# A change to a kernel

A Trainium2 kernel in Tile. Each change is traced through the code before it is run; then its result is given, and at the end why.

## The inputs

From the reference program:

~~~python
D_MODEL = 1024
BATCH = 1
SEQ = 512
DEPTH = 1
GRID_W = 64
CTX_LEN = 256
N_DA_HEADS = 4
DA_HEAD_DIM = 64
DA_V_DIM = 2 * DA_HEAD_DIM
QK_WIDTH = N_DA_HEADS * 2 * DA_HEAD_DIM
ATTN_WIDTH = N_DA_HEADS * DA_V_DIM
N_FOURIER_GROUPS = 4
FOURIER_GROUP_DIM = 128
FOURIER_WIDTH = N_FOURIER_GROUPS * FOURIER_GROUP_DIM
MIX_WIDTH = ATTN_WIDTH + FOURIER_WIDTH
IN_PROJ_WIDTH = 2 * QK_WIDTH + ATTN_WIDTH + FOURIER_WIDTH
ROPE_THETA = 10000.0
ROPE_AXIS_DIM = DA_HEAD_DIM // 2
Q_BLOCK = 128
N_GROUPS = 4
EXPERTS_PER_GROUP = 8
N_EXPERTS = N_GROUPS * EXPERTS_PER_GROUP
TOP_K = 2
D_EXPERT = 512
MOE_BLOCK = 128
N_MOD = 6
EPS = 1e-6
DEPTH_2 = 2
N_MIXERS = 2
N_A_LAYERS = (DEPTH_2 + 1) // 2
N_B_LAYERS = DEPTH_2 // 2
NORM_EPS = 1e-5
D_FF = 4 * D_MODEL
S5_WIDTH = D_MODEL
S5_GROUP = 16
S5_GROUPS = S5_WIDTH // S5_GROUP
S5_STATE = 64
S5_CHUNK = 128
S5_DT_MIN = 0.001
S5_DT_MAX = 0.1
M2_D_INNER = 2 * D_MODEL
M2_HEADDIM = 64
M2_HEADS = M2_D_INNER // M2_HEADDIM
M2_GROUPS = 4
def setup_inputs(seed=0):
    out = dict(first_inputs(seed))
    for name, value in second_inputs(seed + 1).items():
        if name != "x":
            out[name + "_2"] = value
    return out
def setup_inputs(seed=0):
    import zlib
    import numpy as np
    out = dict(_drawn_inputs(seed))
    spreads = {}
    factors = {'g_mix_norm': 8.0,
     'g_ffn_norm': 4.646,
     'lambda_q1': 8.0,
     'lambda_k1': 8.0,
     'lambda_q2': 2.842,
     'lambda_k2': 48.416,
     'g_subln': 8.0,
     'b_router_group': 8.0,
     'b_router_expert': 8.0,
     'g_final': 2.722,
     'norm_mix_g_2': 8.578,
     's5_lambda_re_2': 64.0,
     's5_lambda_im_2': 49.832,
     's5_log_dt_2': 58.072,
     's5_b_re_2': 64.0,
     's5_b_im_2': 64.0,
     's5_c_re_2': 64.0,
     's5_c_im_2': 64.0,
     's5_b_glu_2': 29.921,
     'm2_conv_b_2': 41.829,
     'm2_d_2': 200.0,
     'm2_norm_g_2': 28.311,
     'norm_mlp_g_2': 4.136}
    for name, (base, spread) in spreads.items():
        noise = np.random.default_rng([zlib.crc32(name.encode()), seed]).standard_normal(out[name].shape)
        drawn = base * np.exp(spread * noise) if base else spread * noise
        out[name] = jnp.asarray(drawn.astype(out[name].dtype))
    for name, factor in factors.items():
        out[name] = (out[name] * factor).astype(out[name].dtype)
    return out
~~~

## The kernel

This version passes the check below. Parts that the changes do not touch are left out, as marked.

~~~python
import math
from contextlib import ExitStack
import numpy as np
import concourse.bass as bass
import concourse.tile as tile
from concourse import mybir
F32 = mybir.dt.float32
F32R = mybir.dt.float32r
BF = mybir.dt.bfloat16
I32 = mybir.dt.int32
AF = mybir.ActivationFunctionType
ALU = mybir.AluOpType
# ... lines 13 to 15 left out
ADD, SUB, MUL, MAX, MIN = ALU.add, ALU.subtract, ALU.mult, ALU.max, ALU.min
EQ, GE, GT, LE, LT = ALU.is_equal, ALU.is_ge, ALU.is_gt, ALU.is_le, ALU.is_lt
D = 1024
# ... lines 19 to 21 left out
def const_tables():
# ... lines 23 to 36 left out
    axis, i, half = d // 32, d % 16, (d % 32) // 16
    ang = (pos[:, axis] * inv[i][None, :]).astype(f).astype(np.float64).T
    t["rope"] = np.stack([np.cos(ang), np.where(half == 0, -1.0, 1.0)[:, None] * np.sin(ang)], 1).astype(f)
# ... lines 40 to 46 left out
INPUTS = [
# ... lines 48 to 53 left out
    "m2_w_out_2", "final_norm_g_2",
# ... lines 55 to 59 left out
        self.t, self.at, self.o = t, {}, 0
    def tile(self, shape, dt, tag=None, name=None):
        n = int(np.prod(shape[1:]))
        if tag not in self.at:
            self.at[tag] = self.o
            self.o += n
            assert self.o <= self.t.shape[1]
        o = self.at[tag]
        v = self.t[0:shape[0], o:o + n]
        if dt != F32:
            v = v.bitcast(dt)
        if len(shape) == 2:
            return v
        nm = "abcd"[:len(shape) - 1]
        return v.rearrange("p (%s) -> p %s" % (" ".join(nm), " ".join(nm)), **dict(zip(nm, shape[1:])))
class Build:
# ... lines 76 to 79 left out
        self.line = self.pinned = None
# ... lines 81 to 91 left out
    def psum_s(self, shape=(128, 512), name="s"):
# ... lines 93 to 95 left out
    def raw(self, src, shape, name="w", q=None):
        w = self.rawp.tile(list(shape), F32, tag="raw", name=name)
# ... lines 98 to 109 left out
    def pin(self, i):
        if self.pinned:
            if self.line is not True:
# ... lines 113 to 122 left out
    def wunits(self, w2d, r0, c0, K=8, nc_=256, wp=None):
        kn = self.ucap // nc_
        for k0 in range(0, K, kn):
            n = min(kn, K - k0)
            r = r0 + k0 * 128
            src = w2d[r:r + n * 128, c0:c0 + nc_].rearrange("(k p) n -> p k n", p=128)
# ... lines 129 to 132 left out
    def gemm_T(self, w2d, r0, c0, rhs, n=512, K=8, nm=2, units=None):
        outs = [[self.psum(name="pt") for _ in range(nm)] for _ in rhs]
        units = units or list(self.wunits(w2d, r0, c0, K, nm * 128))
# ... lines 136 to 143 left out
    def gemm_halves(self, w2d, c0, outs, rhs):
        for k0 in (0, 4):
            units = list(self.wunits(w2d, k0 * 128, c0, 4, 256))
# ... lines 147 to 151 left out
    def gemm_tok(self, w2d, c0, lhs, npair, parts=((0, 8),)):
# ... lines 153 to 155 left out
        for r, K in parts:
            units = [(r // 128 + k, h, l) for k, h, l in self.wunits(w2d, r, c0, K, 256)]
# ... lines 158 to 163 left out
    def rsqrt_small(self, v, shape, pool, name):
        nc = self.nc
        T = lambda dt, n: pool.tile(list(shape), dt, tag=name + n, name=name + n)
# ... lines 167 to 235 left out
    def ada_two(self, w2d, n, pool):
        nc = self.nc
        w = pool.tile([128, 8, 512], F32, tag="w", name="adaw")
        for k0 in (0, 4):
            nc.sync.dma_start(w[:, k0:k0 + 4],
                              w2d[k0 * 128:(k0 + 4) * 128, n * 512:(n + 1) * 512].rearrange("(k p) n -> p k n", p=128))
        return w
    def ada_two_sum(self, w):
        nc = self.nc
        pt = self.psum_z(name="ada")
# ... lines 246 to 249 left out
        sb = self.tp.tile([128, 512], F32, tag="ada", name="adasb")
        nc.scalar.activation(sb, pt, AF.Copy)
        return sb
    def ada_cols(self, w2d, c, n):
        nc = self.nc
        acc = self.adap.tile([128, 512], F32, tag="acc", name="adaacc", bufs=2)
        for k in range(8):
            w = self.adap.tile([128, 512], F32, tag="w", name="adaw", bufs=3)
            nc.sync.dma_start(w, w2d[k * 128:(k + 1) * 128, n * 512:(n + 1) * 512])
            ck = self.sil[:, c * 16 + k:c * 16 + k + 1]
            if k == 0:
                nc.vector.tensor_scalar(acc, w, ck, None, op0=MUL)
            else:
                nc.vector.scalar_tensor_tensor(acc, w, ck, acc, op0=MUL, op1=ADD)
        return self.split(acc, (128, 512), self.adap, name="acc")
    def ada_list(self, items):
        nc = self.nc
        todo = []
        def total(acc, b, pt, dst, bias):
            for j in range(2):
                i = nc.tensor.matmul(pt, self.row1[:, 3 - b:7 - b], acc[j], start=(b == 0 and j == 0), stop=(b == 3 and j == 1),
# ... lines 271 to 280 left out
        for w2d, c, n0, dst, bias in items:
            pt = None
            for b in range(4):
                acc = self.ada_cols(w2d, c, n0 + b)
                if b == 0:
                    pt = self.psum_z((4, 512), name="ada")
                todo.append((acc, b, pt, dst, bias))
                yield
                if len(todo) == 2:
                    total(*todo.pop(0))
        for x in todo:
            total(*x)
    def ada_quads(self, items, tile, total):
        nc = self.nc
        for w2d, c, n0, nb, dst, bias in items:
            pt = self.psum_z(name="ada")
            for b in range(nb):
                for k0 in (0, 4):
                    for hf in range(2):
# ... lines 300 to 302 left out
                        nc.sync.dma_start(w, w2d[k0 * 128:(k0 + 4) * 128, c0:c0 + 256].rearrange("(k p) n -> p k n", p=128))
# ... lines 304 to 309 left out
            acc = total()
            nc.scalar.activation(acc, pt, AF.Copy)
            pc = self.psum_z((128, 4, 4), name="pac")
            for q in range(4):
                nc.tensor.matmul(pc[:, q], acc[:, q * 128:(q + 1) * 128], self.selc, start=True, stop=True,
# ... lines 315 to 321 left out
    def row_bcast(self, dst, col):
        nc = self.nc
        for k4 in range(2):
            pt = self.psum((128, 4, 128), name="prow")
            for k in range(4):
                nc.tensor.transpose(pt[:, k], col[:, 4 * k4 + k:4 * k4 + k + 1].to_broadcast([128, 128]), self.ident)
            nc.scalar.activation(dst[:, k4 * 512:(k4 + 1) * 512], pt.rearrange("p k q -> p (k q)"), AF.Copy)
    def pre(self):
        nc, a, tc = self.nc, self.a, self.tc
        wp = self.wp
# ... lines 332 to 334 left out
        mod = tp.tile([128, 16, 2], F32, tag="mod", name="mod")
# ... lines 336 to 363 left out
        def modulated(hf):
            for n in (hf, 2 + hf):
                sb = self.ada_two_sum(w[n])
                pt = self.pst.tile([128, 4, 2], F32, tag="t", name="pcol")
                for q in range(4):
                    nc.tensor.matmul(pt[:, q], sb[:, q * 128:(q + 1) * 128], self.selc[:, 0:2], start=True, stop=True,
                                     skip_group_check=True)
                nc.vector.tensor_tensor(mod[:, n * 4:n * 4 + 4], pt,
                                        self.col["bada"][:, n * 4:n * 4 + 4, None].to_broadcast([128, 4, 2]), op=ADD)
            f = slice(4 * hf, 4 * hf + 4)
            nc.vector.tensor_copy(sh[:, :, f], mod[:, 4 * hf:4 * hf + 4, :].rearrange("p k j -> p j k"))
            nc.vector.tensor_scalar(sc[:, :, f], mod[:, 8 + 4 * hf:12 + 4 * hf, :].rearrange("p k j -> p j k"), 1.0, None, op0=ADD)
            nc.vector.tensor_tensor(sc[:, :, f], sc[:, :, f], self.col["g_mix"][:, None, f].to_broadcast([128, 2, 4]), op=MUL)
# ... lines 377 to 417 left out
        at = self.pool(cx, "attn", 2, side="right")
# ... lines 419 to 435 left out
        with tc.high_priority(offset=-200):
# ... lines 437 to 470 left out
        for n in range(4):
            cs = slice(n * 256, n * 256 + 256)
            for t2, pt in enumerate(self.gemm_tok(w_out, n * 256, lhs, 2, ((512, 4), (0, 2)))):
                o = tp.tile([128, 2, 256], F32, tag="ada", name="o")
                nc.vector.tensor_tensor(o, pt, g1[:, None, cs].to_broadcast([128, 2, 256]), op=MUL)
# ... lines 476 to 478 left out
        pt = self.psum_z((16, 128), name="psp")
# ... lines 480 to 493 left out
        nc.vector.tensor_tensor(wrs, wr, sc2[:, :, None].to_broadcast([128, 8, 36]), op=MUL)
        pt = self.psum_z((128, 36), name="pct")
        for k in range(8):
            nc.tensor.matmul(pt, sh2[:, k:k + 1].to_broadcast([128, 128]), wr[:, k], start=(k == 0), stop=(k == 7))
        nc.vector.tensor_tensor(br, pt, br, op=ADD)
# ... lines 499 to 501 left out
        for n in range(4):
# ... lines 503 to 508 left out
            for t2 in range(2):
                ts_ = slice(2 * t2, 2 * t2 + 2)
                o = tp.tile([128, 2, 256], F32, tag="ada", name="o")
                nc.vector.tensor_tensor(o, pt[:, ts_], g1[:, None, cs].to_broadcast([128, 2, 256]), op=MUL)
# ... lines 513 to 530 left out
        for nm, c in (("lgg", slice(0, 4)), ("lge", slice(4, 36))):
            w = c.stop - c.start
            l = tp.tile([128, 4, w], F32, tag=nm, name=nm, bufs=1)
            nc.vector.tensor_tensor(l, plg[:, :, c], rs[:, :, None].to_broadcast([128, 4, w]), op=MUL)
            nc.vector.tensor_tensor(l, l, br[:, None, c].to_broadcast([128, 4, w]), op=ADD)
            lg.append(l)
# ... lines 537 to 555 left out
        self.side = self.ada_quads(ada0[1:], lambda: self.rawp.tile([128, 4, 256], F32, tag="raw", name="adaw"),
                                   lambda: self.nrm.tile([128, 512], F32, tag="sq", name="adaacc"))
        return mod0
    def fourier(self, hh, hl, tp):
        nc, a = self.nc, self.a
        tab = []
        for eo in range(2):
            tab.append(self.raw(a["dft_n"][:, eo].rearrange("p b c n -> p (b c) n"), (128, 4, 256), name="dft"))
        small = self.rawp.tile([128, 2, 512], F32, tag="raw", name="fsm")
# ... lines 565 to 615 left out
        self.at = tp
# ... lines 617 to 659 left out
    def attention(self, h, v, mix):
        nc, tp = self.nc, self.at
        q, kk = self.qq[h], self.kk[h]
        T = lambda n, sh: tp.tile(list(sh), F32, tag=n, name=n)
        on = T("on", [128, 4, 128])
# ... lines 665 to 707 left out
        pt = psT((128, 512), "pmix")
# ... lines 709 to 713 left out
    def exp_acc(self, x, shape, pool, name):
        nc = self.nc
        T = lambda n, dt=F32: pool.tile(list(shape), dt, tag=name + n, name=name + n)
# ... lines 717 to 736 left out
    def router(self, lg, tp):
        nc, a, g = self.nc, self.a, self.g
        tt, ts, stt, red = nc.vector.tensor_tensor, nc.vector.tensor_scalar, nc.vector.scalar_tensor_tensor, nc.vector.tensor_reduce
        T = lambda n, sh: tp.tile(list(sh), F32, tag="r_" + n, name="r_" + n)
        gm, gs, t1, io = T("gm", (128, 4, 1)), T("gs", (128, 4, 1)), T("t1", (128, 4, 4)), T("io", (128, 4, 32))
        gl, el = lg
        b4 = lambda x, n: x.to_broadcast([128, 4, n])
        iota32 = self.iota[:, None, 0:32].to_broadcast([128, 4, 32])
        iota4 = self.iota[:, None, 0:4].to_broadcast([128, 4, 4])
# ... lines 746 to 757 left out
        stt(mc[0], oh.rearrange("p t g -> p (t g)")[:, :, None].to_broadcast([128, 16, 8]), -3.0e38, mc[1], op0=MUL, op1=ADD)
# ... lines 759 to 775 left out
        for s in range(3):
            nc.tensor.matmul(pp[:, s + 1:4], self.ones_b, A[:, s:s + 1].to_broadcast([128, 3 - s, 32]), start=False,
# ... lines 778 to 798 left out
    def one_hot(self, oh, places):
        ne = oh.shape[2]
        self.nc.vector.tensor_tensor(oh, self.places[:, None, None, :].to_broadcast([128, 4, ne, 64]),
                                     places[:, :, :, None].to_broadcast([128, 4, ne, 64]), op=EQ)
# ... lines 803 to 816 left out
    def moe(self):
# ... lines 818 to 823 left out
        last = (id(wu), 1, 1)
        ahead = {last: part(wu, 1, 1, nc.gpsimd)}
        ahead.update({(id(w), kh, i): part(w, i, kh) for w in (wg, wu) for kh in range(2) for i in range(2)
                      if (id(w), kh, i) != last})
# ... lines 828 to 830 left out
        def part_d(e, hf, w=None):
            if w is None:
# ... lines 833 to 840 left out
        with ExitStack() as cx:
# ... lines 842 to 859 left out
            nxt = prepare(0)
# ... lines 861 to 867 left out
            for st in range(8):
                e0 = st * 4
                oh2, xg = nxt
                if st < 7:
                    nxt = prepare(st + 1)
                for pr in range(2):
                    eA = e0 + 2 * pr
                    so = pr * 128
                    quarters = [(nxt[1], nxt[0], 256, (k, k + 2)) for k in range(0, 8, 2)] if st < 7 else []
                    quarters = quarters[2 * pr:2 * pr + 2] if st else quarters[:4 * pr]
                    G, U = gu("G"), gu("U")
                    for w, pt in ((wg, G), (wu, U)):
                        for kh in range(2):
                            if eA == 0 and w is wg:
                                self.gather(xg, oh2, 256, (4 * kh, 4 * kh + 4))
                            ws = [part(w, eA + i, kh) if eA else ahead.pop((id(w), kh, i)) for i in range(2)]
# ... lines 884 to 891 left out
                            if (w is wg) and kh == 0:
# ... lines 893 to 910 left out
                    half = len(quarters) // 2
                    for q in quarters[:half]:
# ... lines 913 to 920 left out
                    for q in quarters[half:]:
# ... lines 922 to 928 left out
                    for kh in range(2):
                        ws = [ahead.pop((id(wd), kh, i)) if eA == 0 and (id(wd), kh, i) in ahead else
# ... lines 931 to 960 left out
    def moe_overflow(self, ws):
# ... lines 962 to 964 left out
        with ExitStack() as cx:
            op = self.pool(cx, "over", 1)
            T = lambda n, sh, dt=F32: op.tile(list(sh), dt, tag="o_" + n, name="o_" + n)
            w, on = T("w", (128, 32)), T("on", (128, 32))
            nb, cum, ni = self.plan
            cur, ei = T("cur", (128, 1)), T("ei", (128, 1), I32)
            ec, base = T("ec", (128, 1)), T("base", (128, 1))
            nc.vector.memset(cur, 0.0)
            n = nc.values_load(ni[0:1, 0:1], min_val=0, max_val=16)
            with tc.For_i(0, n, 1):
                ts(w, cum, cur, None, op0=LE)
# ... lines 976 to 981 left out
                tt(base, cur, base, op=SUB)
                ts(base, base, 1.0, 64.0, op0=ADD, op1=MUL)
                ts(base, base, 1.0, None, op0=ADD)
                ts(cur, cur, 1.0, None, op0=ADD)
                sel = T("sel", (128, 4, 32))
                pl, gt = T("pl", (128, 4, 1)), T("gt", (128, 4, 1))
                onb = on[:, None, :].to_broadcast([128, 4, 32])
# ... lines 989 to 994 left out
                tt(oh, self.iota[:, None, :].to_broadcast([128, 4, 64]), pl.to_broadcast([128, 4, 64]), op=EQ)
# ... lines 996 to 1043 left out
    def end_first(self, scale):
# ... lines 1045 to 1078 left out
        return sg, self.token_bcast(r[:, 1], self.psum_s), self.token_bcast(r[:, 0], self.psum_s)
    def mods2_list(self, layer, mod):
        return [(self.a["ada_w_2"][layer], 1, n, mod[:, n * 4:n * 4 + 16],
                 self.col["bada%d" % layer][:, n * 4:n * 4 + 16]) for n in (0, 4, 8)]
    def mods2_scale(self, layer, mod, o, nm):
        self.nc.vector.scalar_tensor_tensor(mod[:, o:o + 8], mod[:, o:o + 8], 1.0, self.col["%s%d" % (nm, layer)], op0=ADD, op1=MUL)
    def rstd(self, n, ts_=range(4)):
        nc, acc, pool = self.nc, self.acc, self.nrm
        ps = self.psum_s((128, len(ts_)), name="pss")
        for i, t in enumerate(ts_):
            nc.tensor.matmul(ps[:, i:i + 1], acc[:, t * 128:(t + 1) * 128], self.ones[:, 0:1], start=True, stop=True,
                             skip_group_check=True)
        v = pool.tile([128, len(ts_)], F32, tag="nv", name="nv")
        nc.vector.tensor_scalar(v, ps, 1.0 / n, 1e-5, op0=MUL, op1=ADD)
        return self.rsqrt_small(v, (128, len(ts_)), pool, "nr")
    def rstd_bcast(self, n, ts_=range(4)):
        return self.token_bcast(self.rstd(n, ts_), self.psum_s)
    def token_bcast(self, r, psum=None):
        bc = (psum or self.psum)(name="bc")
        for t in range(r.shape[1]):
            self.nc.tensor.transpose(bc[:, t * 128:(t + 1) * 128], r[:, t:t + 1].to_broadcast([128, 128]), self.ident)
        return bc
    def sumsq(self, src, k, c=slice(0, 512)):
        nc = self.nc
        if k == 0:
            if c.start == 0:
                self.acc = self.nrm.tile([128, 512], F32, tag="acc", name="acc", bufs=1)
            nc.scalar.activation(self.acc[:, c], src[:, c], AF.Square)
        else:
            sq = self.nrm.tile([128, 512], F32, tag="sq", name="sq")[:, c]
            nc.scalar.activation(sq, src[:, c], AF.Square)
            nc.vector.tensor_tensor(self.acc[:, c], self.acc[:, c], sq, op=ADD)
    def norm_view(self, scale, shift, view, bc):
        nc, x = self.nc, self.x
        hh, hl = self.B(dt=F32R, name="hh"), self.B(dt=F32R, name="hl")
        for k in range(8):
            t = self.nrm.tile([128, 512], F32, tag="sq", name="t")
            nc.vector.scalar_tensor_tensor(t, x[:, k], scale[:, k:k + 1], bc, op0=MUL, op1=MUL)
# ... lines 1117 to 1121 left out
    def norm_half(self, hh, hl, scale, shift, th, bc):
        nc, x = self.nc, self.x
        c = self.half(th)
        for k in range(8):
            t = self.nrm.tile([128, 512], F32, tag="sq", name="t")[:, c]
            nc.vector.scalar_tensor_tensor(t, x[:, k, c], scale[:, k:k + 1], bc, op0=MUL, op1=MUL)
            h, l = hh[:, k, c], hl[:, k, c]
            nc.scalar.activation(h, t, AF.Identity, bias=shift[:, k:k + 1])
            yield nc.vector.scalar_tensor_tensor(l, t, shift[:, k:k + 1], h.bitcast(F32), op0=ADD, op1=SUB)
    def half(self, th):
        return slice(256 * th, 256 * th + 256)
    def halves(self, w2d, r0, c0, rhs, w=128, nm=2, K=8):
        units = list(self.wunits(w2d, r0, c0, K, w * nm, self.bw))
        def f(th, outs, start):
            c = self.half(th)
            for m, o in enumerate(outs):
                ms = slice(w * m, w * m + w)
                for k, h, l in units:
                    i = self.mm3(o, (h[:, ms], l[:, ms]), [v[:, c] for v in rhs[k]], k == 0 and start[m], k == K - 1)
            return i
        return f
    def boundary(self, last, scale, shift, w2d, blocks):
        tc = self.tc
        self.at_k = {1: [3], 4: [0, 1, 3, 6]}
        hh, hl = self.B(dt=F32R, name="hh"), self.B(dt=F32R, name="hl")
        hx = [(hh[:, k], hl[:, k]) for k in range(8)]
        with ExitStack() as cx:
            self.bw = self.pool(cx, "bw", 6, side="right")
            rstd = lambda th: self.rstd_bcast(D, range(2 * th, 2 * th + 2))[:, 0:256]
            products, rest = last()
            for i, f in enumerate(products):
                rest[i](0, f(0))
            bc = rstd(0)
            ps = [f(1) for f in products]
            n = len(ps)
            for k, iv in enumerate(self.norm_half(hh, hl, scale, shift, 0, bc)):
                for i in range(n):
                    if k == (self.at_k[n][i]):
                        with tc.issue_after(iv.ins):
                            rest[i](1, ps[i])
            fs = [self.halves(w2d, 0, c0, hx, w, nm) for c0, w, nm, _ in blocks]
            outs = [[al((w, 512), name="pt") for _ in range(nm)] for _, w, nm, al in blocks]
            for th in range(2):
                for i, (f, os_) in enumerate(zip(fs, outs)):
                    ip = f(th, [o[:, self.half(th)] for o in os_], [th == 0] * len(os_))
                    if th == 0 and i == 0:
                        with tc.issue_after(ip.ins):
                            bc = rstd(1)
                if th == 0:
                    for _ in self.norm_half(hh, hl, scale, shift, 1, bc):
                        pass
        return hx, outs
    def mlp_first(self, layer, mod, last):
        return self.boundary(last, mod[:, 32:40], mod[:, 24:32], self.a["mlp_w1_2"][layer],
                             [(256 * u, 128, 2, self.psum) for u in range(2)])
    def mlp(self, layer, mod, pool, hx, first):
        nc, a, x = self.nc, self.a, self.x
        w1, w2 = a["mlp_w1_2"][layer], a["mlp_w2_2"][layer]
        for gq in range(8):
            ab = self.B((128, 2, 4, 512), F32R, name="ab")
            for u in range(2):
                if gq:
                    next(self.side, None)
                if gq:
                    (pts,) = self.gemm_T(w1, 0, gq * 512 + u * 256, [(hx, 512)])
                else:
                    pts = first[u]
                for m in range(2):
                    q = pool.tile([128, 512], F32, tag="t2", name="q")
                    r = pool.tile([128, 512], F32, tag="t2", name="r")
                    nc.scalar.activation(r, pts[m], AF.Relu)
                    nc.vector.tensor_tensor(q, r, r, op=MUL)
                    i = 2 * u + m
                    nc.scalar.activation(ab[:, 0, i], q, AF.Copy)
                    nc.vector.tensor_tensor(ab[:, 1, i], q, ab[:, 0, i].bitcast(F32), op=SUB)
            ax = [(ab[:, 0, k], ab[:, 1, k]) for k in range(4)]
            if gq == 7:
                return lambda: self.out_halves(w2, gq * 512, ax, mod[:, 40:48])
            for n in range(4):
                if gq:
                    next(self.side, None)
# ... lines 1203 to 1227 stand in the diff
        if last:
            self.sumsq(self.x[:, k], k, c)
    def finish(self, last):
        nc, x = self.nc, self.x
        o = self.B((128, 4, D), name="o")
        dst = self.out[0].rearrange("(t p) d -> p t d", p=128)
        for th in range(2):
            for f, g in zip(*last):
                g(th, f(th))
            c = self.half(th)
            for k in range(8):
                nc.vector.tensor_scalar(x[:, k, c], x[:, k, c], self.col["fin"][:, k:k + 1], None, op0=MUL)
            r = self.rstd(D, range(2 * th, 2 * th + 2))
            for t in range(2 * th, 2 * th + 2):
                for k4 in range(2):
                    pt = self.psum(name="pfin")
                    for k in range(4):
                        nc.tensor.transpose(pt[:, k * 128:(k + 1) * 128], x[:, k4 * 4 + k, t * 128:(t + 1) * 128], self.ident)
                    nc.scalar.activation(o[:, t, k4 * 512:(k4 + 1) * 512], pt, AF.Copy, scale=r[:, t - 2 * th:t - 2 * th + 1])
                nc.sync.dma_start(dst[:, t], o[:, t])
    def s5_tables(self, op, scr):
        nc, a = self.nc, self.a
        tt, ts, stt = nc.vector.tensor_tensor, nc.vector.tensor_scalar, nc.vector.scalar_tensor_tensor
        self.s5k = [self.dr.tile([8, 16, 15, 16], F32, name="s5k%d" % b) for b in range(8)]
        self.s5d = [[self.dr.tile([128, 1024], F32, name="s5d%d_0" % b), self.dr.tile([128, 1024], F32, name="s5d%d_1" % b),
                     self.dr.tile([128, 4, 256], F32, name="s5c%d" % b)] for b in range(8)]
        self.rho = self.g.tile([128, 64], F32, name="rho")
        Pw = [op.tile([128, 64, 8], F32, "s_P%d" % j) for j in range(2)]
        Qw = [op.tile([128, 64, 9], F32, "s_Q%d" % j) for j in range(2)]
        phc = op.tile([128, 6, 2, 32], F32, "s_phc")
        cf = op.tile([128, 2, 64], F32, "s_cf")
        self.s5_params(scr, Pw, Qw, phc, cf)
        z = scr.tile([8, 112], F32, "s_z")
        nc.vector.memset(z, 0.0)
        for b in range(8):
            nc.gpsimd.dma_start(self.s5k[b][:, :, 0:7, :].rearrange("g h q o -> g h (q o)"), z[:, None, :].to_broadcast([8, 16, 112]))
        return Pw, Qw, phc, cf
    def s5_params(self, sp, Pw, Qw, phc, cf):
        nc, a = self.nc, self.a
        tt, ts, stt = nc.vector.tensor_tensor, nc.vector.tensor_scalar, nc.vector.scalar_tensor_tensor
        T = lambda n, sh=(128, 64), dt=F32: sp.tile(list(sh), dt, tag="s_" + n, name="s_" + n)
        rows = T("rows", (64, 2, 2, 64))
        for i, nm in enumerate(("s5_lambda_re_2", "s5_lambda_im_2")):
            for d in range(2):
                nc.sync.dma_start(rows[:, i, d], a[nm][0])
        ldt = T("ldt")
        nc.sync.dma_start(ldt, bcast_rows(a["s5_log_dt_2"][0], 128))
        lr, li = T("lr"), T("li")
        for i, l in enumerate((lr, li)):
            pt = self.psum((128, 64), name="plam")
            nc.tensor.transpose(pt, rows[:, i].rearrange("g d p -> g (d p)"), self.ident[0:64, 0:64])
            nc.scalar.activation(l, pt, AF.Copy)
        dt, _ = self.exp_acc(ldt, (128, 64), sp, "s_e")
        al, th = T("al"), T("th")
        tt(al, lr, dt, op=MUL)
        tt(th, li, dt, op=MUL)
        er, em = self.exp_acc(al, (128, 64), sp, "s_e")
        k, r, r2, s, c = T("k"), T("r"), T("r2"), T("s"), T("c")
        ts(k, th, 1.0 / (2 * math.pi), 12582912.0, op0=MUL, op1=ADD)
        ts(k, k, 12582912.0, None, op0=SUB)
        p1 = 6.28125
        p2 = float(np.float32(2 * math.pi - p1))
        p2 = float(np.frombuffer((np.frombuffer(np.float32(p2).tobytes(), np.uint32) & np.uint32(0xFFFFF000)).tobytes(), np.float32)[0])
        p3 = 2 * math.pi - p1 - p2
        stt(r, k, -p1, th, op0=MUL, op1=ADD)
        stt(r, k, -p2, r, op0=MUL, op1=ADD)
        stt(r, k, -p3, r, op0=MUL, op1=ADD)
        ts(r, r, 0.5, None, op0=MUL)
        tt(r2, r, r, op=MUL)
        def poly(dst, cs):
            ts(dst, r2, cs[0], cs[1], op0=MUL, op1=ADD)
            for q in cs[2:]:
                tt(dst, dst, r2, op=MUL)
                ts(dst, dst, q, None, op0=ADD)
        f = math.factorial
        poly(s, [(-1) ** i / f(2 * i + 1) for i in range(6, 0, -1)])
        tt(s, s, r2, op=MUL)
        stt(s, s, 1.0, r, op0=ADD, op1=MUL)
        poly(c, [(-1) ** i / f(2 * i) for i in range(7, -1, -1)])
        sn, cm, cn = T("sn"), T("cm"), T("cn")
# ... lines 1308 to 1351 left out
        def powers(o, n):
            done = 1
            step = 0
            while done < n:
                cnt = min(done, n - done)
                so, do = slice(0, cnt), slice(done, done + cnt)
                wr, wi = [pw[:, step, j, :, None].to_broadcast([128, 64, cnt]) for j in range(2)]
# ... lines 1359 to 1375 left out
    def s5_blocks(self, sp, Pw, Qw, phc, cf):
# ... lines 1377 to 1380 left out
        for hb in range(16):
# ... lines 1382 to 1403 left out
            br, bi = [cf[:, j, None, gs, None].to_broadcast([128, 2, 4, 16]) for j in range(2)]
# ... lines 1405 to 1410 left out
            for dst, W, src, n in ((pbv, Pw, Bb, 8), (m3, Qw, Cd, 9)):
                w = [W[j][:, gs, :, None].to_broadcast([128, 4, n, 16]) for j in range(2)]
                x = [src[:, j, :, None, :].to_broadcast([128, 4, n, 16]) for j in range(2)]
# ... lines 1414 to 1425 left out
            tt(dd, dd, self.ident[0:16, None, 0:16].to_broadcast([16, 4, 16]), op=MUL)
# ... lines 1427 to 1438 left out
    def s5_phases(self, sp, phc, b2):
# ... lines 1440 to 1446 left out
        for lv in range(6):
            n = 1 << lv
            so, do = slice(0, n), slice(n, 2 * n)
            wr, wi = [phc[:, lv, j, gs, None].to_broadcast([128, 8, n]) for j in range(2)]
# ... lines 1451 to 1463 left out
    def s5(self, mod, pool, scale, bc, bcx):
# ... lines 1465 to 1468 left out
        hh, hl = self.norm_view(scale, mod[:, 0:8], view, bc)
# ... lines 1470 to 1476 left out
        T = lambda n, **k: pool.tile([128, 8, 64], F32, tag=k.pop("tag", n), name=n, **k)
        lo, hi = slice(0, 64), slice(64, 128)
        n1, n0 = slice(1, 64), slice(0, 63)
        def prepare(b):
# ... lines 1481 to 1494 left out
            pt = self.psum_s((128, 4, 128), name="pU")
# ... lines 1496 to 1503 left out
        def scan(b, U, m1, m2, m3, ct, sf):
            G = self.psum_s((128, 8, 64), name="pG")
# ... lines 1506 to 1516 left out
            for i in range(2):
                g0 = 32 * i + 4 * b
                nc.scalar.activation(rho[:, 4 * i:4 * i + 4, 1:64], self.rho[:, g0:g0 + 4, None].to_broadcast([128, 4, 63]), AF.Copy)
# ... lines 1520 to 1530 left out
        def outputs(b, U, sv, m1, m3):
            y = self.psum_s((128, 4, 128), name="pY")
            for i in range(4):
                for w, m in ((U, m1), (sv, m3)):
                    for hf in range(2):
                        g = hf * 4 + i
                        nc.tensor.matmul(y[hf * 64:hf * 64 + 64, i], w[:, g], m[:, g], start=(w is U), stop=(w is sv),
# ... lines 1538 to 1543 left out
        def features(b):
            for c in (b // 2, 4 + b // 2):
                hs = slice(64 * (c // 4), 64 * (c // 4) + 64)
                pt = self.psum_s((128, 8, 64), name="pgT")
# ... lines 1548 to 1571 left out
        w0 = [self.rawp.tile([128, 2, 2, 256], F32, tag="raw", name="w") for _ in range(4)]
# ... lines 1573 to 1599 left out
        def glu(n, c, pv, pg):
            for m in range(2):
                i = 2 * n + m
                sg = self.nrm.tile([128, 512], F32, tag="sq", name="sg")[:, c]
                nc.scalar.activation(sg, pg[m], AF.Sigmoid, bias=bg[:, 8 + i:9 + i])
                nc.vector.scalar_tensor_tensor(sg, pv[m], bg[:, i:i + 1], sg, op0=ADD, op1=MUL)
                self.residual(i, sg, mod[:, 16 + i:17 + i], c=c)
# ... lines 1607 to 1609 left out
        for i, c in enumerate(cols):
            cur, units = units, list(self.wunits(wglu, 0, cols[i + 1])) if i < 3 else None
            ps = (ps if i % 2 else []) + self.gemm_T(wglu, 0, c, [(gx, 512)], units=cur)
# ... lines 1613 to 1618 left out
        self.mods2_scale(0, mod, 32, "nmlp")
        def left():
            fs = [self.halves(wglu, 0, c0 + 768, gx) for c0 in (0, D)]
            def products(th):
                ps = []
                for f in fs:
                    pt = self.psum((128, 2, 256), name="pt")
                    ps.append([pt[:, 0], pt[:, 1]])
                    f(th, ps[-1], [True, False])
                return ps
            return [products], [lambda th, ps: glu(3, self.half(th), *ps)]
        return left
    def ssd_first(self, mod, last):
        return self.boundary(last, mod[:, 8:16], mod[:, 0:8], self.a["m2_w_in_2"][0], [(5120, 32, 1, self.psum_s)] +
                             [(2048 + (16 + 4 * i) * 128, 128, 1, self.psum) for i in range(2)])
    def ssd(self, mod, pool, hx, first):
# ... lines 1635 to 1651 left out
        def decays():
# ... lines 1653 to 1656 left out
            pt = self.psum_s((128, 4, 32), name="pcT")
# ... lines 1658 to 1674 left out
            stt(e, dtT, -1.0, al[:, None, :].to_broadcast([128, 4, 32]), op0=MUL, op1=MUL)
            yield
            pt = self.psum_s((128, 4, 32), name="pcs")
            nc.tensor.matmul(pt, self.le, e, start=True, stop=True)
            nc.vector.tensor_copy(csT, pt)
            pt = self.psum_s((32, 512), name="pcr")
# ... lines 1681 to 1684 left out
            pt = self.psum_s((128, 4, 32), name="pend")
            nc.tensor.matmul(pt, self.ident[:, 127:128].to_broadcast([128, 128]), csT, start=True, stop=True)
# ... lines 1687 to 1690 left out
        def conv(ch, pt, dst):
            acc = pool.tile([128, 512], F32, tag="t2", name="cacc")
            w = [self.col["convw%d" % k][:, ch:ch + 1] for k in range(4)]
            nc.scalar.activation(acc, pt, AF.Copy, scale=w[3])
            for k in range(1, 4):
                stt(acc[:, k:512], pt[:, 0:512 - k], w[3 - k], acc[:, k:512], op0=MUL, op1=ADD)
            nc.scalar.activation(dst, acc, AF.Silu, bias=self.col["convb"][:, ch:ch + 1])
# ... lines 1698 to 1716 left out
        def mix(g, BC, XZ, side):
# ... lines 1718 to 1720 left out
            pt = self.psum_s((128, 4, 128), name="pBk")
# ... lines 1722 to 1725 left out
            pt = self.psum_s((128, 4, 128), name="pcb")
            for c in range(4):
                nc.tensor.matmul(pt[:, c], BC[:, 0, blk(c)], BC[:, 1, blk(c)], start=True, stop=True, skip_group_check=True)
            tt(cb, pt, self.le[:, None, :].to_broadcast([128, 4, 128]), op=MUL)
# ... lines 1730 to 1733 left out
            for m in range(4):
                pt = self.psum_s((128, 4, 128), name="pxd")
                for c in range(4):
                    nc.tensor.transpose(pt[:, c], xs[:, m, blk(c)], self.ident)
                tt(xd[:, :, m * 128:(m + 1) * 128].rearrange("p c (h q) -> p c h q", q=64),
                   pt.rearrange("p c (h q) -> p c h q", q=64),
                   dtT[:, :, 8 * g + 2 * m:8 * g + 2 * m + 2, None].to_broadcast([128, 4, 2, 64]), op=MUL)
                if m % 2 and g < 3:
                    next(side, None)
            prev = pool.tile([128, 3, 512], F32, tag="prev", name="prev", bufs=1)
            for c in range(3):
                xdd = pool.tile([128, 512], F32, tag="t2", name="xdd")
                nc.gpsimd.tensor_tensor(p8(xdd), p8(xd[:, c]), dec[:, c, hs, None].to_broadcast([128, 8, 64]), op=MUL)
                pt = self.psum_s(name="pst")
                nc.tensor.matmul(pt, Bk[:, c], xdd, start=True, stop=True)
                if c == 0:
                    nc.scalar.activation(prev[:, 0], pt, AF.Copy)
                else:
                    tt(p8(prev[:, c]), p8(prev[:, c - 1]), cdec[:, c, hs, None].to_broadcast([128, 8, 64]), op=MUL)
                    tt(prev[:, c], prev[:, c], pt, op=ADD)
            if g == 3:
                yh = self.B((128, 8, 512), F32R, name="yh")
            for m in range(4):
                next(side, None)
                y = self.psum_s(name="py")
                src = csd[8 * g + 2 * m:8 * g + 2 * m + 2]
                bcs = pool.tile([128, 2, 512], F32, tag="bcs", name="bcs", bufs=3)
                nc.sync.dma_start(bcs, bass.AP(tensor=src.tensor, offset=src.offset, ap=[[0, 128], [512, 2], [1, 512]]))
                heads = []
                for j in range(2):
                    h = 8 * g + 2 * m + j
                    b = bcs[:, j]
                    ec = pool.tile([128, 384], F32, tag="ec", name="ec", bufs=3)
                    nc.scalar.activation(ec, b[:, 128:512], AF.Exp)
                    nc.gpsimd.tensor_tensor(ec, ec, BC[:, 1, 128:512], op=MUL)
                    L = b.rearrange("p (c q) -> p c q", c=4)
                    for c in range(4):
                        ts(L[:, c], L[:, c], csT[:, c, h:h + 1], 0.0, op0=SUB, op1=MIN)
                    nc.scalar.activation(L, L, AF.Exp)
                    tt(L, L, cb, op=MUL)
                    heads.append((L, ec, slice((2 * m + j) * 64, (2 * m + j) * 64 + 64)))
                for c in range(4):
                    for j, (L, ec, pc) in enumerate(heads):
                        nc.tensor.matmul(y[64 * j:64 * j + 64, blk(c)], xd[:, c, pc], L[:, c], start=(c == 0), stop=(c == 0),
                                         tile_position=(0, 64 * j), skip_group_check=True)
                    for j, (L, ec, pc) in enumerate(heads):
                        if c:
                            nc.tensor.matmul(y[64 * j:64 * j + 64, blk(c)], prev[:, c - 1, pc], ec[:, blk(c - 1)], start=False,
                                             stop=True, tile_position=(0, 64 * j), skip_group_check=True)
                stt(xs[:, m], xs[:, m], dcol[:, 4 * g + m:4 * g + m + 1], y, op0=MUL, op1=ADD)
                tt(sz[:, m], sz[:, m], xs[:, m], op=MUL)
                if g == 3:
                    gm = self.col["m2g"][:, 12 + m:13 + m]
                    nc.scalar.activation(yh[:, m], sz[:, m], AF.Copy, scale=gm)
                    stt(yh[:, 4 + m], sz[:, m], gm, yh[:, m].bitcast(F32), op0=MUL, op1=SUB)
                self.sumsq(sz[:, m], m)
            if g == 3:
                for _ in side:
                    pass
                return [(yh[:, k], yh[:, 4 + k]) for k in range(4)]
            bc = self.rstd_bcast(512)
            for _ in side:
                pass
            yh = pool.tile([128, 8, 512], F32R, tag="yh", name="yh", bufs=1)
            for m in range(4):
                t = pool.tile([128, 512], F32, tag="t2", name="t")
                stt(t, sz[:, m], self.col["m2g"][:, 4 * g + m:4 * g + m + 1], bc, op0=MUL, op1=MUL)
                nc.scalar.activation(yh[:, m], t, AF.Copy)
                tt(yh[:, 4 + m], t, yh[:, m].bitcast(F32), op=SUB)
            return [(yh[:, k], yh[:, 4 + k]) for k in range(4)]
        def out(g, yx):
            for n in range(4):
                (pts,) = self.gemm_T(a["m2_w_out_2"][0], g * 512, n * 256, [(yx, 512)], K=4)
                for m in range(2):
                    self.residual(2 * n + m, pts[m], mod[:, 16 + 2 * n + m:17 + 2 * n + m], False)
                yield
        def beside(g, XZ, yx, nxt):
            yield from gates(g, XZ)
            if g:
                yield from out(g - 1, yx)
            if nxt:
                yield from project(g + 1, *nxt)
        new = lambda: (pool.tile([128, 2, 512], F32, tag="BC", name="BC"), self.B((128, 8, 512), name="XZ"))
        cur, yx = new(), None
        dec_steps = decays()
        for _ in project(0, *cur):
            next(dec_steps, None)
# ... lines 1821 to 1833 stand in the diff
            self.ucap = 1024
            self.ps = self.pool(c2, "psa", 2, space=PSUM)
            self.pss = self.pool(c2, "pss", 2, space=PSUM)
            self.pst = self.pool(c2, "pst", 1, space=PSUM)
            self.tp = self.pool(c2, "tp", 2)
            self.tp.tile([128, 56], F32, name="shift2", bufs=1)
            self.w_ctx, self.ada_ctx = ExitStack(), ExitStack()
            self.rawp = self.pool(self.w_ctx, "raws", 4)
            self.wp = self.pool(self.w_ctx, "wps", 2)
            self.adap = self.pool(self.ada_ctx, "adap", 2)
            m0 = self.pre()
        with ExitStack() as c2:
            self.ps = self.pool(c2, "psm", 2, space=PSUM)
            self.moe()
        self.ring_ctx.close()
        self.s5_ctx.close()
        self.ps = self.pool(self.ctx, "psa", 4, space=PSUM)
        self.pss = self.pool(self.ctx, "pss", 3, space=PSUM)
        self.ucap = 1024
        self.rawp = self.pool(self.ctx, "ring2", 6, side="right")
        self.wp = self.pool(self.ctx, "wp", 2, side="right")
        self.nrm = self.pool(self.ctx, "nrm", 3)
        with ExitStack() as c2:
            self.tp = self.pool(c2, "tp2", 2)
            sc = self.end_first(m0[:, 8:16])
        with ExitStack() as c2:
            sp = self.pool(c2, "s5", 4)
            self.tabp = self.pool(c2, "s5tab", 2)
            last = self.s5(m0, sp, *sc)
        hx = self.mlp_first(0, m0, last)
        m1 = self.g.tile([128, 48], F32, name="mod1")
        self.side = self.ada_list(self.mods2_list(1, m1))
        with ExitStack() as c2:
            mp = self.pool(c2, "mlp", 2)
            self.adap = self.pool(c2, "adap2", 2)
            last = self.mlp(0, m0, mp, *hx)
            for _ in self.side:
                pass
            self.mods2_scale(1, m1, 8, "nmix")
            self.mods2_scale(1, m1, 32, "nmlp")
        hx = self.ssd_first(m1, last)
        with ExitStack() as c2:
            last = self.ssd(m1, self.pool(c2, "ssd", 2), *hx)
        hx = self.mlp_first(1, m1, last)
        with ExitStack() as c2:
            last = self.mlp(1, m1, self.pool(c2, "mlp1", 2), *hx)
        with ExitStack() as c2:
            self.bw = self.pool(c2, "bw1", 4, side="right")
            self.finish(last())
def kernel(**inputs):
    import concourse.bacc as bacc
    from concourse.bass_utils import run_bass_kernel_spmd
    nc = bacc.Bacc("TRN2", target_bir_lowering=False, num_devices=1)
    arrays, aps = {}, {}
    host = {k: np.ascontiguousarray(inputs[k]) for k in INPUTS}
    host.update(const_tables())
    for name, v in host.items():
        arrays["in_" + name] = v
        aps[name] = nc.dram_tensor("in_" + name, v.shape, mybir.dt.from_np(v.dtype), kind="ExternalInput").ap()
    out = nc.dram_tensor("out_0", (1, S, D), F32, kind="ExternalOutput").ap()
    with tile.TileContext(nc) as tc:
        with ExitStack() as ctx:
            Build(tc, aps, out, ctx).program()
    r = run_bass_kernel_spmd(nc, [arrays], core_ids=[0])
    return r.results[0]["out_0"]
~~~

## The check

Each version is built for the chip and then run in the instruction-level simulator with its race detector on. The run must end, and the outputs must be finite and agree with the reference within bounds. A version can fail by a data race, a semaphore race, a deadlock, NaN or inf, wrong values, a read of memory that it has not written, or a refusal by the build. The simulator fills memory that was never written with NaN and refuses most reads of bytes that still belong to an earlier tile. Tile gives a tile its slot at its first write; tiles of one tag take their slots in the order in which the code first writes them, while other ready work may be reordered; a deadlock over slots is found when the kernel is built. The race detector takes semaphore waits and drains, with what follows from them, as order. Queue order serves between TensorE's matmuls and transposes, except in the row-tile case below; on another engine it does not order a compute instruction's write after an earlier compute instruction's read, whatever the distance. It also counts as data races, when nothing orders them, two engines on one PSUM bank and 32-partition quadrant, reads included; two matmuls from different row tiles of one tiling mode into one bank and quadrant; and two Pool instructions in which different Q7 cores both read or both write the same 16 partitions, the cores being counted from each operand's start partition. A wait on an engine's compute instruction covers its earlier compute instructions. Most reads of SBUF or PSUM bytes last written under another tensor's name are refused, padding included.

## Change 1, to the kernel above

~~~diff
--- before.py
+++ after.py
@@ -1203,25 +1203,37 @@
                 (pts,) = self.gemm_T(w2, gq * 512, n * 256, [(ax, 512)], K=4)
                 for m in range(2):
                     self.residual(2 * n + m, pts[m], mod[:, 40 + 2 * n + m:41 + 2 * n + m], False)
-    def out_halves(self, w2d, r0, yx, gate, factors=None):
+    def out_halves(self, w2d, r0, yx, gate, n_norm=0, by=None):
+        r, held = [], []
         fs = [self.halves(w2d, r0, n * 256, yx, K=4) for n in range(4)]
-        by = factors and factors()
-        def products(f):
+        def products(n):
             def g(th):
                 pt = self.psum((128, 2, 256), name="pt")
-                f(th, [pt[:, 0], pt[:, 1]], [True, False])
+                fs[n](th, [pt[:, 0], pt[:, 1]], [True, False])
+                if n_norm and th == 0 and n == 0:
+                    r.append(self.rstd(n_norm))
+                if n_norm and th == 0 and n == 1:
+                    self.nc.scalar.activation(by, self.token_bcast(r[0], self.psum_s), AF.Copy)
+                    r.append(by)
                 return pt
             return g
+        def add(n, th, pt):
+            if n_norm:
+                t = self.nrm.tile([128, 512], F32, tag="sq", name="ptn").rearrange("p (m n) -> p m n", m=2)
+                self.nc.vector.tensor_tensor(t, pt, r[1][:, None, self.half(th)].to_broadcast([128, 2, 256]), op=MUL)
+                pt = t
+            for m in range(2):
+                self.residual(2 * n + m, pt[:, m], gate[:, 2 * n + m:2 * n + m + 1], c=self.half(th))
         def rest(n):
             def g(th, pt):
-                if by is not None:
-                    t = self.nrm.tile([128, 2, 256], F32, tag="sq", name="ptn")
-                    self.nc.vector.tensor_tensor(t, pt, by[:, None, self.half(th)].to_broadcast([128, 2, 256]), op=MUL)
-                    pt = t
-                for m in range(2):
-                    self.residual(2 * n + m, pt[:, m], gate[:, 2 * n + m:2 * n + m + 1], c=self.half(th))
+                if n_norm and th == 0 and n == 0:
+                    held.append(pt)
+                    return
+                if held:
+                    add(0, 0, held.pop())
+                add(n, th, pt)
             return g
-        return [products(f) for f in fs], [rest(n) for n in range(4)]
+        return [products(n) for n in range(4)], [rest(n) for n in range(4)]
     def residual(self, k, src, gate, last=True, c=slice(0, 512)):
         xs = self.x[:, k, c]
         self.nc.vector.scalar_tensor_tensor(xs, src, gate, xs, op0=MUL, op1=ADD)
@@ -1821,13 +1833,9 @@
         for g in range(4):
             nxt = new() if g < 3 else None
             yx = mix(g, *cur, beside(g, cur[1], yx, nxt))
-            cur = nxt
-        def factors():
-            bc = self.rstd_bcast(512)
-            sb = self.nrm.tile([128, 512], F32, tag="sq", name="bcs")
-            nc.scalar.activation(sb, bc, AF.Copy)
-            return sb
-        return lambda: self.out_halves(a["m2_w_out_2"][0], 3 * 512, yx, mod[:, 16:24], factors)
+            last, cur = cur[1], nxt
+        by = last[:, 0]
+        return lambda: self.out_halves(a["m2_w_out_2"][0], 3 * 512, yx, mod[:, 16:24], 512, by)
     def program(self):
         self.setup()
         with ExitStack() as c2:
~~~

### Trace

1. The diff in order.
   - `out_halves` takes `n_norm=0, by=None` in place of `factors`, and makes lists `r` and `held`.
   - `products(n)` now indexes `fs[n]`. At `th == 0` it runs `self.rstd(n_norm)` after product 0 (PSUM pool "pss", `nrm` small tags). After product 1 it runs `token_bcast` into "pss" and a ScalarE copy into `by`.
   - `add` scales a PSUM tile by `r[1]` into an `nrm` "sq" tile, then runs two residuals.
   - `rest(n)` parks the first PSUM tile in `held` and adds it at the next call.
   - In `ssd` the group loop keeps `last = cur[1]`, and `by = last[:, 0]` is a view of the final XZ tile from `self.B`. The "sq" tile `bcs` and `factors` go away.

2. Does `last` name the right tile? `last, cur = cur[1], nxt` evaluates its right side first. At g=0, `last` is XZ0 and `cur` the new pair. At g=3, `cur[1]` is XZ3 and `nxt` is None, so `last` is XZ3 and `by` is its [128, 512] F32 block 0. The shape matches `by[:, None, half]` broadcast to [128, 2, 256].

3. Is block 0 of XZ3 still needed when it is overwritten? The readers are in `mix` at g=3: the transposes of `xs[:, m]`, `stt(xs[:, m], ...)`, `tt(sz[:, m], ...)`, the `yh` writes and `sumsq(sz[:, m], m)`. All are traced before `mix` returns. The products read `yx`, which at g=3 is `yh`, a separate `self.B` tile. So block 0 is dead in either half. The ScalarE copy is a write after reads by TensorE and VectorE on a tracked tile, and Tile generates those waits from the access history.

4. Does the storage outlive `ssd`'s pool, which closes before `mlp_first(1, ...)` calls `last()`? XZ comes from `self.B`, not from `pool`; `yh` came the same way and is read after the close too. The definition of `B` is left out, but its lifetime must cover `yh` and `hx` in any case.

5. Can the longer life of XZ3 starve `self.B`? In `mix(2)`, `project(3, *nxt)` writes XZ3 while reading `hx` (hh and hl), and XZ2 is still in use. That is four live B tiles of 16 KiB per partition beside `x`, so at least four slots exist for them, whichever way tags are named. In the boundary the live ones are XZ3 (for `by`), `yh`, `hh`, `hl`: four beside `x`. The old hx pair was freed after `gates(g, XZ)` in group 3 and XZ2 after group 2. `hh` and `hl` are first written in `norm_half`, and two slots are free for them even with XZ3 and `yh` still held.

6. Could slot order turn this into a cycle? `hh` needs its slot at k=0, before `rest[0](1, ps[0])` reads `by` again. Were the slots handed out in strict rotation over four, a later XZ tile would have landed on the slot of `hh` while `project(3)` still needed it. Thus the free-slot rule or a deeper ring holds, and `hh` does not wait for XZ3. The next `ab` tile is written in `mlp`, after the last `rest(1)`.

7. Which accumulator does `self.rstd(512)` read? First trips of `for i, f in enumerate(products): rest[i](0, f(0))`:
   - i=0: product 0 into PSUM, then `rstd(512)` reads `self.acc`, still group 3's. `rest[0]` parks the tile.
   - i=1: product 1, `token_bcast(r[0])`, copy into `by`, `r` becomes two long. `rest[1]` pops the parked tile and runs `add(0, 0, ...)`. There `sumsq` with k=0 and c.start=0 makes a new `acc`. Then comes `add(1, 0, ...)`.
   - i=2 and i=3: `held` is empty, so add directly; k runs 4 to 7.
   The old `acc` was consumed before the new one (bufs=1) is first written, so its slot is released by the four `rstd` matmuls. k order stays 0 to 7, as the k==0 overwrite requires.

8. The second half: `ps = [f(1) for f in products]` skips both conditional branches. `rest[0](1, ...)` has th=1, so it does not park; `held` is empty; `add(0, 1, ...)` writes `acc[:, 256:512]` at k=0 with no new tile. Every half of every pair is added once: 4 pairs at th 0 and 4 at th 1. No tile is left in `held`.

9. PSUM slots: "psa" has 4. At th=0 the parked tile plus product 1 take two. `add` releases pair 0 once `by` exists, and `by` depends on the `rstd` matmuls and the rsqrt chain, none of which needs "psa". At th=1 four tiles fill the four slots, all earlier ones being read out. In "pss" (3 slots), `pss` then `bc` are used and released by VectorE and ScalarE reads, and the later `rstd(0)` takes its own pair. PE meets transposes waiting on VectorE work, which waits on earlier PE matmuls only, so the queue is not circular.

10. Bank conflicts: `pt`, `pss` and `bc` are distinct live tiles, and the Trainium skill (PSUM page) warns that two engines on one bank and quadrant collide. Tile guards same-bank pairs within a tensor and gives live tensors disjoint banks. The `[True, False]` start flags for the two halves of a `pt` are unchanged: one clear of the bank, and the second group overwrites clear bits.

11. Operand legality: `add` has one PSUM input (`pt`) and one SBUF input (`by`), with SBUF output. The Trainium skill (PSUM page) allows VectorE one PSUM tensor input, so this holds. The residual then reads SBUF `t`, the scalar column and `x`, all from partition 0. The `nrm` tile rearranged "p (m n)" with m=2 gives [128, 2, 256], matching `pt`.

12. The "sq" tag with 3 slots: formerly `bcs` occupied one throughout. Now `t` and `sq` alternate with `norm_half`'s `t`, so pressure falls. `t` stays until its second residual, beside one `sq` at a time: two slots.

13. The arithmetic: `yh` at g=3 carries the gain but no rstd, and the product is linear in it per token. Multiplying the output by the token's factor over 512 channels is the former computation with the same source and factor; only the time of forming it moved.

14. Other callers: `mlp` passes four arguments, so `n_norm` is 0, `by` is unused, and `add` goes straight to the residual. `finish` zips four products with four rests. `s5`'s `left` has its own lists and does not call this function.

15. Forecast: no fault emerges. The riskiest access is the ScalarE write into `last[:, 0]`, kept live across the first writes of `hh` and `hl`. It is closed by the demand of `yield from project(g + 1, *nxt)` in group 2 for four tiles beside `x` and by the traced readers in `mix`. The hidden body of `B` leaves a small doubt.

Verdict before the run: it passes the check (chance of passing: 88 in 100).

### Result

The version passed the check. It also gave the right result on a Trainium2 chip.

## Why change 1 passed

A near version deadlocked:

~~~text
DeadlockException: Deadlock detected!
Tile wh_16839 (needed by I-16841, InstActivation from kernel.py::107) is waiting for a slot of tag 'wh' (without tag= or offset=, a tile's tag is its name) of pool 'wp' (bufs=2); all of that tag's slots are held by wh_16771, wh_16805.
Tile acc_16186 (needed by I-16187, InstActivation from kernel.py::1106) is waiting for a slot of tag 'acc' (without tag= or offset=, a tile's tag is its name) of pool 'nrm' (bufs=1); all of that tag's slots are held by tokby_16176.
[cut]
~~~

From that version to this one:

~~~diff
--- before.py
+++ after.py
@@ -1204,5 +1204,5 @@
                 for m in range(2):
                     self.residual(2 * n + m, pts[m], mod[:, 40 + 2 * n + m:41 + 2 * n + m], False)
-    def out_halves(self, w2d, r0, yx, gate, n_norm=0):
+    def out_halves(self, w2d, r0, yx, gate, n_norm=0, by=None):
         r, held = [], []
         fs = [self.halves(w2d, r0, n * 256, yx, K=4) for n in range(4)]
@@ -1214,5 +1214,4 @@
                     r.append(self.rstd(n_norm))
                 if n_norm and th == 0 and n == 1:
-                    by = self.nrm.tile([128, 512], F32, tag="acc", name="tokby", bufs=1)
                     self.nc.scalar.activation(by, self.token_bcast(r[0], self.psum_s), AF.Copy)
                     r.append(by)
@@ -1835,6 +1834,7 @@
             nxt = new() if g < 3 else None
             yx = mix(g, *cur, beside(g, cur[1], yx, nxt))
-            cur = nxt
-        return lambda: self.out_halves(a["m2_w_out_2"][0], 3 * 512, yx, mod[:, 16:24], 512)
+            last, cur = cur[1], nxt
+        by = last[:, 0]
+        return lambda: self.out_halves(a["m2_w_out_2"][0], 3 * 512, yx, mod[:, 16:24], 512, by)
     def program(self):
         self.setup()
~~~

The weak place is the per-token factor `by`. It is read by `add` in both token halves, while the first `add` also creates a new `acc`: `sumsq` at k=0 with `c.start == 0` takes tag "acc" with `bufs=1`.

The near version put the factor in that same tag as `tokby`. The message says so: `acc_16186`, needed by an activation, waits while `tokby_16176` holds the only slot. Releasing `tokby` needs the th=1 adds. `boundary` traces those under `tc.issue_after(iv.ins)`, behind `norm_half` instructions that need `bc = rstd(0)`, which reads the new `acc`. That closes the cycle. The wait of `wh_16839` in pool 'wp' is likely downstream, since matmuls stop freeing weight slots.

Here `by = last[:, 0]` lies in the final XZ tile. Its block 0 is finished with once the g=3 work traced in `mix` has read it, and Tile orders the overwrite. Tag "acc" then holds only accumulators; the old one is freed by the four matmuls of `rstd(512)`, which need nothing from the new one.

The deciding rule, one slot per live tile of a `bufs=1` tag, comes from the code and the message.

The trace in hindsight. The deciding step is 7: the old `acc` is last read by the four `rstd` matmuls before the new one is first written. It does not name the cycle that a factor stored in "acc" would make. Steps 4, 5 and 6 lean on the left-out body of `B`. Step 6 infers its slot rule from the passing demand. Step 3 takes the place of `xs` and `sz` inside XZ from left-out lines. The pass settles that XZ3 can stay live beside `yh`, `hh` and `hl` and that the build finds no slot cycle; the chip run gave the right result.

To carry over. When a change moves a long-lived value into borrowed storage, list the tiles first written during its life and check whether its last reader waits on any of them in the same tag, including through `issue_after` edges.
